# Wider use of the Winograd block product in the input projection, with the weight sums formed by DMA and the signs rearranged to suit

A Trainium2 kernel in Tile, reviewed for correctness before it was run.

## The reference

~~~python
import math
import jax, jax.numpy as jnp
from jax import lax
import numpy as np
D_MODEL = 4096
BATCH = 1
SEQ = 256
DEPTH = 1
N_META = 16
ATTN_HEADS = 16
HEAD_DIM = 128
D_ATTN = ATTN_HEADS * HEAD_DIM
D_CONV = D_MODEL - D_ATTN
CONV_GROUPS = 16
CONV_WIDTH = 3
D_MIX = D_ATTN + D_CONV
D_IN = 4 * D_ATTN + 4 * D_CONV
Q_BLOCK = 128
EPS = 1e-6
kernel_name = "hymba_stickbreak_shortconv_hybrid"
def rmsnorm(x, g):
    xf = x.astype(jnp.float32)
    y = xf * lax.rsqrt(jnp.mean(xf * xf, axis=-1, keepdims=True) + EPS)
    return (y * g.astype(jnp.float32)).astype(x.dtype)
def group_rmsnorm(x, g, groups):
    shp = x.shape
    xf = x.astype(jnp.float32).reshape(shp[:-1] + (groups, shp[-1] // groups))
    y = xf * lax.rsqrt(jnp.mean(xf * xf, axis=-1, keepdims=True) + EPS)
    return (y.reshape(shp) * g.astype(jnp.float32)).astype(x.dtype)
def stick_breaking_attention(q, k, v):
    L = q.shape[2]
    scale = 1.0 / math.sqrt(HEAD_DIM)
    bounds = [(0, min(N_META, L))] + [(s, min(s + Q_BLOCK, L)) for s in range(N_META, L, Q_BLOCK)]
    outs = []
    for q0, q1 in bounds:
        qb = q[:, :, q0:q1].astype(jnp.float32)
        kb = k[:, :, :q1].astype(jnp.float32)
        vb = v[:, :, :q1].astype(jnp.float32)
        z = jnp.einsum('bhqd,bhkd->bhqk', qb, kb) * scale
        t_pos = jnp.arange(q0, q1)[:, None]
        s_pos = jnp.arange(q1)[None, :]
        mask = s_pos < t_pos
        log_beta = jax.nn.log_sigmoid(z)
        log_keep = jnp.where(mask, jax.nn.log_sigmoid(-z), 0.0)
        after = lax.cumsum(log_keep, axis=3, reverse=True) - log_keep
        a = jnp.where(mask, jnp.exp(log_beta + after), 0.0)
        outs.append(jnp.einsum('bhqk,bhkd->bhqd', a, vb))
    return jnp.concatenate(outs, axis=2).astype(v.dtype)
def short_conv(u, w):
    L = u.shape[1]
    up = jnp.pad(u, ((0, 0), (CONV_WIDTH - 1, 0), (0, 0)))
    y = up[:, 0:L] * w[0]
    for i in range(1, CONV_WIDTH):
        y = y + up[:, i:i + L] * w[i]
    return y
def hybrid_layer(x, norm_g, w_in, conv_w, attn_norm_g, conv_norm_g, w_out):
    B, L, _ = x.shape
    h = rmsnorm(x, norm_g)
    p = h @ w_in
    cuts = [D_ATTN, 2 * D_ATTN, 3 * D_ATTN, 4 * D_ATTN,
            4 * D_ATTN + D_CONV, 4 * D_ATTN + 2 * D_CONV, 4 * D_ATTN + 3 * D_CONV]
    q, k, v, g_attn, b_conv, c_conv, h_conv, z_conv = jnp.split(p, cuts, axis=-1)
    def heads(t):
        return t.reshape(B, L, ATTN_HEADS, HEAD_DIM).transpose(0, 2, 1, 3)
    o = stick_breaking_attention(heads(q), heads(k), heads(v))
    o = o.transpose(0, 2, 1, 3).reshape(B, L, D_ATTN)
    o = group_rmsnorm(o * jax.nn.silu(g_attn), attn_norm_g, ATTN_HEADS)
    y = b_conv * short_conv(c_conv * h_conv, conv_w)
    y = group_rmsnorm(y * jax.nn.silu(z_conv), conv_norm_g, CONV_GROUPS)
    return x + jnp.concatenate([o, y], axis=-1) @ w_out
def setup_inputs(seed: int = 0) -> dict:
    key = jax.random.key(seed)
    ks = jax.random.split(key, 10)
    f32 = jnp.float32
    x = jax.random.normal(ks[0], (BATCH, SEQ, D_MODEL), f32)
    meta_tokens = jax.random.normal(ks[1], (N_META, D_MODEL), f32)
    norm_g = 1.0 + 0.01 * jax.random.normal(ks[2], (DEPTH, D_MODEL), f32)
    w_in = jax.random.normal(ks[3], (DEPTH, D_MODEL, D_IN), f32) * (D_MODEL ** -0.5)
    conv_w = jax.random.normal(ks[4], (DEPTH, CONV_WIDTH, D_CONV), f32) * (CONV_WIDTH ** -0.5)
    attn_norm_g = 1.0 + 0.01 * jax.random.normal(ks[5], (DEPTH, D_ATTN), f32)
    conv_norm_g = 1.0 + 0.01 * jax.random.normal(ks[6], (DEPTH, D_CONV), f32)
    w_out = jax.random.normal(ks[7], (DEPTH, D_MIX, D_MODEL), f32) * (D_MIX ** -0.5)
    final_norm_g = 1.0 + 0.01 * jax.random.normal(ks[8], (D_MODEL,), f32)
    return {"x": x, "meta_tokens": meta_tokens, "norm_g": norm_g, "w_in": w_in,
            "conv_w": conv_w, "attn_norm_g": attn_norm_g, "conv_norm_g": conv_norm_g,
            "w_out": w_out, "final_norm_g": final_norm_g}
def reference(x, meta_tokens, norm_g, w_in, conv_w, attn_norm_g, conv_norm_g, w_out, final_norm_g):
    B = x.shape[0]
    meta = jnp.broadcast_to(meta_tokens.astype(x.dtype)[None], (B, N_META, D_MODEL))
    hs = jnp.concatenate([meta, x], axis=1)
    for l in range(DEPTH):
        hs = hybrid_layer(hs, norm_g[l], w_in[l], conv_w[l], attn_norm_g[l],
                          conv_norm_g[l], w_out[l])
    return rmsnorm(hs, final_norm_g)[:, N_META:]
_drawn_inputs = setup_inputs
def setup_inputs(seed=0):
    import zlib
    import numpy as np
    out = dict(_drawn_inputs(seed))
    spreads = {}
    factors = {'norm_g': 4.176, 'attn_norm_g': 8.0, 'conv_norm_g': 8.0, 'final_norm_g': 5.659}
    for name, (base, spread) in spreads.items():
        noise = np.random.default_rng([zlib.crc32(name.encode()), seed]).standard_normal(out[name].shape)
        drawn = base * np.exp(spread * noise) if base else spread * noise
        out[name] = __import__('jax').numpy.asarray(drawn.astype(out[name].dtype))
    for name, factor in factors.items():
        out[name] = (out[name] * factor).astype(out[name].dtype)
    return out
~~~

## The kernel before

This version passed the check below.

~~~python
import math
from contextlib import ExitStack
import concourse.bass as bass
import concourse.tile as tile
from concourse import mybir
from concourse._compat import with_exitstack
F32 = mybir.dt.float32
F32R = mybir.dt.float32r
I32 = mybir.dt.int32
AF = mybir.ActivationFunctionType
ALU = mybir.AluOpType
AX = mybir.AxisListType
P = 128
D = 4096
KC = D // P
SEQ = 256
META = 16
L = SEQ + META
XROW = 320
HEADS = 16
UNITS = 32
UNITS_PER = 16
GROUPS = 8
EPS = 1e-6
ZW = 416
NEG = -1.0e30
SEED = float(0x5F1FFFF9)
NA = 2.38924456
NB = 0.703952253
RS = -0.375 * NB
WARM = 10
LOADS, SPLITS, RING = 8, 5, 6
SJ = (4, 6, 8, 10, 12, 14)
G0, CW0, AG0, CG0, NPAR = 0, 32, 80, 96, 112
@with_exitstack
def kernel_body(ctx, tc, xt, xin, xm, par, fg, w1, w2, out):
    nc = tc.nc
    const = ctx.enter_context(tc.tile_pool(name="const", bufs=1))
    wk = ctx.enter_context(tc.tile_pool(name="wk", bufs=1))
    wp = ctx.enter_context(tc.tile_pool(name="wp", bufs=4))
    wp.tile([P, 8], F32, name="pad_w", bufs=1)
    pp = ctx.enter_context(tc.tile_pool(name="pp", bufs=1, space=bass.MemoryType.PSUM))
    dp = ctx.enter_context(tc.tile_pool(name="dp", bufs=1, space=bass.MemoryType.DRAM))
    turn = [0]
    hd = {}
    def bank(nm, i=None):
        if i is None:
            i = turn[0] % 8 if "w_out" in hd else 4 + turn[0] % 4
            turn[0] += 1
        return pp.tile([P, 512], F32, tag=f"b{i}", name=nm)
    ones = wk.tile([P, P], F32, tag="zl", name="ones")
    nc.vector.memset(ones, 1.0 / P)
    warm = bank("warm")
    for _ in range(WARM):
        nc.tensor.matmul(out=warm[:, :P], lhsT=ones, rhs=ones, start=True, stop=True)
    pt = const.tile([P, NPAR], F32, name="pt")
    nc.sync.dma_start(out=pt, in_=par)
    pieces = []
    ends = {}
    fin = {}
    ms = [("m", g) for g in range(GROUPS - 1)]
    for g in range(GROUPS):
        for j in range(KC // 2):
            pieces += [(q, g, j) for q in ("ABTU" if g and j in SJ else "AB")]
            if g == 0 and 4 <= j < 13:
                pieces.append(("x", j - 4))
        fin[g] = len(pieces) - 1
        for u, b in ((0, 0), (0, 1), (1, 0), (1, 1), (0, 2), (0, 3), (1, 2), (1, 3)):
            for kc in range(4):
                pieces.append(("p", (2 * g + u, b), kc))
            ends.setdefault(g, []).append(len(pieces) - 1)
            if g == GROUPS - 1 and b == 2 + u:
                pieces += ms[2 * u:2 * u + 2]
    n1 = len(pieces)
    for nb in range(9):
        for kc in range(16 if nb < 7 else 8):
            pieces.append(("o", nb, kc))
            if nb == 0 and kc in (5, 6, 8):
                pieces.append(ms[4 + (kc - 4) // 2])
    n = len(pieces)
    where, c1, c2 = {}, 0, 0
    for i, p in enumerate(pieces):
        if p[0] in "pAB":
            where[i] = w1[c1]
            c1 += 1
        elif p[0] == "o":
            where[i] = w2[c2]
            c2 += 1
    mixd = [dp.tile([P, 4, SEQ], F32, name=f"mixd{g}") for g in range(GROUPS - 1)]
    ident = const.tile([P, P], F32, name="ident")
    nc.vector.memset(ident, 0.0)
    nc.gpsimd.affine_select(out=ident, in_=ident, pattern=[[-1, P]], compare_op=ALU.not_equal, fill=1.0,
                            base=0, channel_multiplier=1)
    eight = const.tile([P, META], F32, name="eight")
    nc.vector.memset(eight, 1.0)
    nc.gpsimd.affine_select(out=eight, in_=eight, pattern=[[-8, META]], compare_op=ALU.is_ge, fill=0.0,
                            base=0, channel_multiplier=1)
    nc.gpsimd.affine_select(out=eight, in_=eight, pattern=[[8, META]], compare_op=ALU.is_ge, fill=0.0,
                            base=7, channel_multiplier=-1)
    at = const.tile([P, 4 * P], F32, name="at")
    nc.vector.memset(at[:, :P], 0.0)
    a3 = const.tile([META, P], F32, name="a3")
    nc.vector.memset(a3, 0.0)
    zmask = const.tile([P, L], F32, name="zmask")
    nc.vector.memset(zmask, 0.0)
    nc.gpsimd.affine_select(out=zmask[:, L - P:], in_=zmask[:, L - P:], pattern=[[-1, P]],
                            compare_op=ALU.is_gt, fill=NEG, base=0, channel_multiplier=1)
    one = const.tile([P, 1], F32, name="one")
    nc.vector.memset(one, 1.0)
    half = const.tile([P, 1], F32, name="half")
    nc.vector.memset(half, 0.5)
    rstd = const.tile([P, L], F32, name="rstd")
    rt = const.tile([P, 2], F32, name="rt")
    rq = const.tile([P, 2], F32, name="rq")
    rt2 = const.tile([P, 2], F32, name="rt2")
    fac = const.tile([P, 8], F32, name="fac")
    sq9 = const.tile([P, 9], F32, name="sq9")
    def rsqrt_raw(src, n, eps, x, y, t):
        v = nc.vector
        v.tensor_scalar(out=x, in0=src, scalar1=eps, scalar2=None, op0=ALU.add)
        v.tensor_scalar(out=y.bitcast(I32), in0=x.bitcast(I32), scalar1=-0.5, scalar2=SEED,
                        op0=ALU.mult, op1=ALU.add)
        v.tensor_tensor(out=t, in0=y, in1=y, op=ALU.mult)
        v.tensor_tensor(out=t, in0=t, in1=x, op=ALU.mult)
        v.scalar_tensor_tensor(out=y, in0=t, scalar=-NA, in1=y, op0=ALU.add, op1=ALU.mult)
        v.scalar_tensor_tensor(out=t, in0=y, scalar=NB * NB, in1=y, op0=ALU.mult, op1=ALU.mult)
        v.tensor_tensor(out=t, in0=t, in1=x, op=ALU.mult)
        v.scalar_tensor_tensor(out=t, in0=t, scalar=-10.0 / 3.0, in1=t, op0=ALU.add, op1=ALU.mult)
        v.scalar_tensor_tensor(out=y, in0=t, scalar=5.0, in1=y, op0=ALU.add, op1=ALU.mult)
        return y
    def small(nm):
        return [wk.tile([P, 4], F32, tag=f"sm{i}", name=f"{nm}{i}") for i in range(3)]
    xctx = ExitStack()
    xp = xctx.enter_context(tc.tile_pool(name="xp", bufs=1, side="right"))
    xs = [xp.tile([P, 4, 2, XROW], F32R, name=f"xs{j}") for j in range(8)]
    xp.tile([P, 40], F32, name="pad_x")
    sctx = ExitStack()
    sp = sctx.enter_context(tc.tile_pool(name="sp", bufs=1))
    S = {j: sp.tile([P, 2, 4, P], F32R, name=f"sum{j}") for j in SJ}
    xr = {}
    def load_x(j, parts=1):
        t = wk.tile([P, 2, L], F32, tag="cb" if j % 2 else "cq", name=f"xr{j}")
        for i in range(parts):
            c = slice(2 * i // parts, 2 * (i + 1) // parts)
            nc.sync.dma_start(out=t[:, c, :], in_=xt[:, 2 * j + c.start:2 * j + c.stop, :])
        xr[j] = t
    def prep_x(j, parts=1):
        t = xr.pop(j)
        x = xs[j // 2][:, 2 * (j % 2):2 * (j % 2) + 2, :, :L]
        for i in range(2):
            g = pt[:, G0 + 2 * j + i:G0 + 2 * j + i + 1]
            if i or parts == 2:
                nc.vector.tensor_scalar(out=t[:, i, :], in0=t[:, i, :], scalar1=g, scalar2=None, op0=ALU.mult)
            else:
                nc.scalar.mul(out=t[:, i, :], in_=t[:, i, :], mul=g)
            if parts == 2:
                nc.scalar.copy(out=x[:, i, 0, :], in_=t[:, i, :])
                nc.vector.tensor_tensor(out=x[:, i, 1, :], in0=t[:, i, :], in1=x[:, i, 0, :].bitcast(F32), op=ALU.subtract)
        if parts == 1:
            nc.scalar.copy(out=x[:, :, 0, :], in_=t)
            nc.vector.tensor_tensor(out=x[:, :, 1, :], in0=t, in1=x[:, :, 0, :].bitcast(F32), op=ALU.subtract)
        if j not in SJ:
            return
        a11, a21 = t[:, 0, META:META + P], t[:, 0, META + P:]
        a12, a22 = t[:, 1, META:META + P], t[:, 1, META + P:]
        f = wk.tile([P, 4, P], F32, tag="u2", name=f"sf{j}", bufs=2)
        v = nc.gpsimd
        v.tensor_tensor(out=f[:, 0, :], in0=a21, in1=a22, op=ALU.add)
        v.tensor_tensor(out=f[:, 2, :], in0=a11, in1=a21, op=ALU.subtract)
        v.tensor_tensor(out=f[:, 1, :], in0=f[:, 0, :], in1=a11, op=ALU.subtract)
        v.tensor_tensor(out=f[:, 3, :], in0=a12, in1=f[:, 1, :], op=ALU.subtract)
        nc.scalar.copy(out=S[j][:, 0], in_=f)
        nc.vector.tensor_tensor(out=S[j][:, 1], in0=f, in1=S[j][:, 0].bitcast(F32), op=ALU.subtract)
    mixh, mixl = [], []
    def open_mix(g0):
        if g0 == 0:
            sctx.close()
        mixp = ctx.enter_context(tc.tile_pool(name=f"mixp{g0}", bufs=1))
        mixh.extend(mixp.tile([P, 4, SEQ], F32R, name=f"mixh{g}") for g in range(g0, g0 + 4))
        mixl.extend(mixp.tile([P, 4, SEQ], F32R, name=f"mixl{g}") for g in range(g0, g0 + 4))
    raws, splits, keep = {}, {}, {}
    def load(i):
        p = pieces[i]
        if p[0] in "TU":
            return
        if p[:2] == ("A", 0) and p[2] > 0:
            load_x(p[2])
        t = wp.tile([P, 1024], F32, tag="raw", name=f"raw{i}", bufs=5)
        raws[i] = t
        if p[0] == "x":
            if p[1] < 8:
                r, c = divmod(p[1], 4)
                nc.sync.dma_start(out=t, in_=xin[r * P:(r + 1) * P, c * 1024:(c + 1) * 1024])
            else:
                nc.sync.dma_start(out=t[:, :512], in_=xm)
        elif p[0] == "m":
            nc.sync.dma_start(out=t.rearrange("p (a b) -> p a b", a=4), in_=mixd[p[1]])
        elif i < 2:
            for h in range(2):
                nc.sync.dma_start(out=t[:, 512 * h:512 * h + 512], in_=where[i][:, 512 * h:512 * h + 512])
                if i == 0 and h == 0:
                    nc.sync.dma_start(out=xr[0][:, 1:, :], in_=xt[:, 1:2, :])
        else:
            nc.sync.dma_start(out=t, in_=where[i])
    sums = {}
    def split(i):
        p = pieces[i]
        if p[:2] == ("A", 0):
            prep_x(p[2], 2 if p[2] == 0 else 1)
        parts = 2 if i < 2 else 1
        if p[0] == "x":
            t = raws.pop(i)
            w = 1024 if p[1] < 8 else 512
            nc.scalar.activation(out=t[:, :w], in_=t[:, :w], func=AF.Square, accum_out=sq9[:, p[1]:p[1] + 1])
            return
        if p[0] == "m":
            t = raws.pop(i).rearrange("p (a b) -> p a b", a=4)
            h, lo = mixh[p[1]], mixl[p[1]]
            nc.scalar.copy(out=h, in_=t)
            nc.vector.tensor_tensor(out=lo, in0=t, in1=h.bitcast(F32), op=ALU.subtract)
            return
        t = sums.pop(p) if p[0] in "TU" else raws.pop(i)
        two = p[0] in "AB" and p[1] and p[2] in SJ
        w = 512 if two and p[0] == "B" else 1024
        if i in keep:
            h, lo = keep[i]
        else:
            h = wp.tile([P, 1024], F32R, tag="wh", name=f"wh{i}", bufs=RING)
            lo = wp.tile([P, 1024], F32R, tag="wl", name=f"wl{i}", bufs=RING)
        for q in range(parts):
            c = slice(q * w // parts, (q + 1) * w // parts)
            nc.scalar.copy(out=h[:, c], in_=t[:, c])
            nc.vector.tensor_tensor(out=lo[:, c], in0=t[:, c], in1=h[:, c].bitcast(F32), op=ALU.subtract)
        splits[i] = (h, lo)
        if two and p[0] == "A":
            sums[p] = t
        elif two:
            a = sums.pop(("A",) + p[1:])
            s = wp.tile([P, 1024], F32, tag="tt", name=f"t{i}", bufs=1)
            for q in range(2):
                c = slice(512 * q, 512 * q + 512)
                nc.vector.tensor_tensor(out=s[:, c], in0=a[:, c], in1=t[:, 512:], op=ALU.subtract)
            nc.vector.tensor_tensor(out=a[:, 512:], in0=a[:, 512:], in1=s[:, :512], op=ALU.add)
            nc.vector.tensor_tensor(out=a[:, :512], in0=t[:, :512], in1=a[:, 512:], op=ALU.subtract)
            sums[("T",) + p[1:]], sums[("U",) + p[1:]] = s, a
    psum = {}
    def mm_k(ps, b, k, h, lo):
        x = xs[k // 4][:, k % 4, :, :L]
        s = 0 if b < 2 else META - 2
        o = ps[:, s:L]
        nc.tensor.matmul(out=o, lhsT=h, rhs=x[:, 0, s:], start=k == 0, stop=False)
        nc.tensor.matmul(out=o, lhsT=h, rhs=x[:, 1, s:], start=False, stop=False)
        nc.tensor.matmul(out=o, lhsT=lo, rhs=x[:, 0, s:], start=False, stop=k == KC - 1)
    def mm_p(key, j, a, h, lo):
        o = psum[key]
        last = left[key] == 1
        nc.tensor.matmul(out=o, lhsT=a[1], rhs=h, start=key not in begun, stop=False)
        begun.add(key)
        nc.tensor.matmul(out=o, lhsT=a[0], rhs=h, start=False, stop=False)
        nc.tensor.matmul(out=o, lhsT=a[0], rhs=lo, start=False, stop=last)
        left[key] -= 1
    begun, left = set(), {}
    D11, D12, D21, D22, P1, P5, P7, P6 = range(8)
    def works(i):
        _, g, j = pieces[i]
        lo_, hi_ = slice(0, 512), slice(512, 1024)
        def a(t, kk):
            k = 2 * j + kk
            return [xs[k // 4][:, k % 4, q, META + t * P:META + (t + 1) * P] for q in range(2)]
        if g == 0 or j not in SJ:
            return {"A": ((D11, a(0, 0), lo_), (D21, a(1, 0), lo_), (D12, a(0, 1), hi_), (D22, a(1, 1), hi_)),
                    "B": ((D11, a(0, 1), lo_), (D21, a(1, 1), lo_), (D12, a(0, 0), hi_), (D22, a(1, 0), hi_))}
        def s(q):
            return [S[j][:, 0, q - 1], S[j][:, 1, q - 1]]
        return {"A": ((P1, a(0, 0), lo_), (D12, s(4), hi_)), "B": ((D11, a(0, 1), lo_),),
                "T": ((P5, s(1), lo_), (P7, s(3), hi_)), "U": ((D21, a(1, 1), lo_), (P6, s(2), hi_))}
    for i, p in enumerate(pieces):
        if p[0] in "ABTU":
            for q, _, _ in works(i)[p[0]]:
                left[p[1], q] = left.get((p[1], q), 0) + 1
    def mm_in(i):
        p = pieces[i]
        if p[0] in "xm":
            return
        wh, wl = splits.pop(i)
        if p[0] == "p":
            _, (u, b), kc = p
            if kc == 0:
                psum[u, b, "p"] = bank(f"mm{u}_{b}")
            for kk in range(8):
                c = slice(kk * P, (kk + 1) * P)
                mm_k(psum[u, b, "p"], b, kc * 8 + kk, wh[:, c], wl[:, c])
            return
        for q, st, c in works(i)[p[0]]:
            key = p[1], q
            if key not in begun:
                psum[key] = bank(f"P{q}_{p[1]}", q)
            mm_p(key, p[2], st, wh[:, c], wl[:, c])
    tasks = []
    def later(at, fn, *args):
        tasks.append((at, fn, args))
    def run_tasks(i):
        ready = [t for t in tasks if t[0] <= i]
        for t in ready:
            tasks.remove(t)
        for t in sorted(ready, key=lambda t: t[0]):
            t[1](*t[2])
    V, A, G, T = nc.vector, nc.scalar, nc.gpsimd, nc.tensor
    def finish_stats():
        sst = wk.tile([P, 4], F32, tag="sm3", name="sst")
        V.tensor_reduce(out=sst[:, 0:1], in_=sq9[:, 0:4], axis=AX.X, op=ALU.add)
        V.tensor_reduce(out=sst[:, 1:2], in_=sq9[:, 4:8], axis=AX.X, op=ALU.add)
        V.tensor_copy(out=sst[:, 2:3], in_=sq9[:, 8:9])
        rep = wk.tile([P, 3, P], F32, tag="u2", name="rep", bufs=2)
        for i in range(3):
            V.tensor_scalar(out=rep[:, i, :], in0=ones, scalar1=sst[:, i:i + 1], scalar2=None, op0=ALU.mult)
        ss = bank("ss_x")
        T.matmul(out=ss[:, :META], lhsT=rep[:, 2, :], rhs=eight, start=True, stop=True)
        T.matmul(out=ss[:, META:META + P], lhsT=rep[:, 0, :], rhs=ident, start=True, stop=True)
        T.matmul(out=ss[:, META + P:L], lhsT=rep[:, 1, :], rhs=ident, start=True, stop=True)
        m = wk.tile([P, L], F32, tag="zm", name="xmean")
        V.tensor_scalar(out=m, in0=ss[:, :L], scalar1=1.0 / 32.0, scalar2=None, op0=ALU.mult)
        x, y, t = (wk.tile([P, L], F32, tag=q, name=f"st{q}", bufs=2 if q == "u2" else 1) for q in ("u2", "zl", "kT1"))
        u = rsqrt_raw(m, L, EPS, x, y, t)
        V.tensor_scalar(out=rstd, in0=u, scalar1=RS, scalar2=None, op0=ALU.mult)
        V.tensor_scalar(out=sst[:, :2], in0=sst[:, :2], scalar1=1.0 / D, scalar2=None, op0=ALU.mult)
        u = rsqrt_raw(sst[:, :2], 2, EPS, *(q[:, :2] for q in small("rt")))
        V.tensor_scalar(out=rt, in0=u, scalar1=RS, scalar2=None, op0=ALU.mult)
        V.tensor_scalar(out=rq, in0=rt, scalar1=1.0 / math.sqrt(P), scalar2=None, op0=ALU.mult)
        V.tensor_tensor(out=rt2, in0=rt, in1=rt, op=ALU.mult)
        for q in range(4):
            V.tensor_scalar(out=fac[:, 2 * q:2 * q + 2], in0=rt if q < 2 else rt2, scalar1=RS, scalar2=None,
                            op0=ALU.mult)
    def blocks(dst, src, n):
        d = dst.rearrange("p (c x) -> p c x", c=n)
        s = src.rearrange("p (c x) -> p c x", c=n)
        for i in range(4):
            for j in range(4):
                o = d[32 * j:32 * j + 32, :, 32 * i:32 * i + 32]
                x = s[32 * i:32 * i + 32, :, 32 * j:32 * j + 32]
                if (i + j) % 2:
                    V.tensor_copy(out=o, in_=x)
                else:
                    A.copy(out=o, in_=x)
    cy = {}
    def k_block(u, src):
        kt = wk.tile([P, L], F32, tag=f"kT{u % 2}", name=f"kT{u}")
        V.tensor_tensor(out=kt, in0=src, in1=rstd, op=ALU.mult)
        hd[u, "k"] = kt
    def v_block(u, src, at_):
        vt = wk.tile([P, L + META], F32, tag="vt", name=f"vt{u}")
        G.memset(vt[:, L:L + META], 0.0)
        V.tensor_tensor(out=vt[:, :L], in0=src, in1=rstd, op=ALU.mult)
        def vtrans():
            y = wk.tile([P, 416], F32, tag="zs", name=f"yv{u}")
            V.transpose(out=y[:, :L + META], in_=vt[:, :L + META])
            vv = wk.tile([P, 2 * P], F32, tag=f"vv{u % 2}", name=f"vv{u}")
            blocks(vv, y[:, :2 * P], 2)
            v3 = wk.tile([META, P], F32, tag=f"v3{u % 2}", name=f"v3{u}")
            for i in range(4):
                A.copy(out=v3[:, 32 * i:32 * i + 32], in_=y[32 * i:32 * i + META, 2 * P:2 * P + 32])
            hd[u, "v"] = (vv, v3)
        later(at_, vtrans)
    def c_block(u, src):
        c = wk.tile([P, SEQ + 2], F32, tag="cc", name=f"cc{u}")
        V.tensor_tensor(out=c, in0=src, in1=rstd[:, META - 2:], op=ALU.mult)
        hd[u, "c"] = c
    def h_block(u, src, at_):
        c = hd.pop((u, "c"))
        V.tensor_tensor(out=c, in0=src, in1=c, op=ALU.mult)
        def conv():
            V.tensor_tensor(out=c, in0=c, in1=rstd[:, META - 2:], op=ALU.mult)
            y = wk.tile([P, SEQ], F32, tag=f"cy{u % 2}", name=f"cy{u}")
            w = [pt[:, CW0 + 3 * u + i:CW0 + 3 * u + i + 1] for i in range(3)]
            V.tensor_scalar(out=y, in0=c[:, 0:SEQ], scalar1=w[0], scalar2=None, op0=ALU.mult)
            V.scalar_tensor_tensor(out=y, in0=c[:, 1:SEQ + 1], scalar=w[1], in1=y, op0=ALU.mult, op1=ALU.add)
            V.scalar_tensor_tensor(out=y, in0=c[:, 2:SEQ + 2], scalar=w[2], in1=y, op0=ALU.mult, op1=ALU.add)
            cy[u] = y
        later(at_, conv)
    def plain_block(u, b, e):
        ps = psum.pop((u, b, "p"))
        if b == 0:
            k_block(u, ps[:, :L])
        elif b == 1:
            v_block(u, ps[:, :L], e + 4 if u % 2 == 0 else e + 2)
        elif b == 2:
            c_block(u, ps[:, META - 2:L])
        else:
            h_block(u, ps[:, META - 2:L], e + 1)
    gr = {}
    def evict_sums(g):
        cq = wk.tile([P, 2, 512], F32, tag="cq", name=f"cq{g}")
        cb = wk.tile([P, 2, 512], F32, tag="cb", name=f"cb{g}")
        gr[g] = dict(cq=cq, cb=cb)
        if g == 0:
            return
        p1, p5, p7, p6 = (psum.pop((g, q)) for q in (P1, P5, P7, P6))
        A.copy(out=cq[:, 0], in_=p1)
        V.tensor_tensor(out=cb[:, 0], in0=p6, in1=cq[:, 0], op=ALU.add)
        V.tensor_tensor(out=cq[:, 1], in0=p7, in1=cb[:, 0], op=ALU.add)
        V.scalar_tensor_tensor(out=cb[:, 0], in0=p5, scalar=-1.0, in1=cb[:, 0], op0=ALU.mult, op1=ALU.add)
        V.scalar_tensor_tensor(out=cb[:, 1], in0=p5, scalar=-1.0, in1=cq[:, 1], op0=ALU.mult, op1=ALU.add)
    def evict(g):
        s = gr[g]
        for q, d in ((D11, s["cq"][:, 0]), (D21, s["cq"][:, 1]), (D12, s["cb"][:, 0]), (D22, s["cb"][:, 1])):
            if g:
                V.tensor_tensor(out=d, in0=psum.pop((g, q)), in1=d, op=ALU.add)
            else:
                A.copy(out=d, in_=psum.pop((g, q)))
        for c, q in (("cq", "h"), ("cb", "c")):
            v = s[c].rearrange("p t (u w x) -> p t u w x", u=2, w=2)
            s[q] = v[:, :, :, 0, :], v[:, :, :, 1, :]
    def silu(g, q):
        z = gr[g][q][1]
        s = wk.tile([P, 2, 2, P], F32, tag="u2", name=f"sg{q}{g}", bufs=2)
        for t in range(2):
            A.activation(out=s[:, t], in_=z[:, t], func=AF.Sigmoid, scale=rt[:, t:t + 1])
            G.tensor_tensor(out=z[:, t], in0=z[:, t], in1=s[:, t], op=ALU.mult)
    def conv_out(g):
        bb, z = gr[g]["c"]
        for t in range(2):
            G.tensor_tensor(out=z[:, t], in0=z[:, t], in1=bb[:, t], op=ALU.mult)
            for u in range(2):
                y = cy[2 * g + u].rearrange("p (t x) -> p t x", t=2)
                G.tensor_tensor(out=z[:, t, u], in0=z[:, t, u], in1=y[:, t], op=ALU.mult)
    def norm(g, q):
        y = gr[g][q][1]
        f = 0 if q == "h" else 4
        ss = wk.tile([P, 4], F32, tag="sm3", name=f"ss{q}{g}")
        j = wk.tile([P, P], F32, tag="junk", name=f"j{q}{g}")
        for t in range(2):
            for u in range(2):
                A.activation(out=j, in_=y[:, t, u], func=AF.Square, scale=(rt if q == "h" else rt2)[:, t:t + 1],
                             accum_out=ss[:, 2 * u + t:2 * u + t + 1])
        V.tensor_scalar(out=ss, in0=ss, scalar1=1.0 / P, scalar2=None, op0=ALU.mult)
        r = rsqrt_raw(ss, 4, EPS, *small(f"n{q}{g}_"))
        V.tensor_tensor(out=ss, in0=r, in1=fac[:, f:f + 4], op=ALU.mult)
        for t in range(2):
            for u in range(2):
                A.mul(out=y[:, t, u], in_=y[:, t, u], mul=ss[:, 2 * u + t:2 * u + t + 1])
    def mix_t(g, q, u, o):
        y = gr[g][q][1]
        for t in range(2):
            T.transpose(out=o[:, t * P:(t + 1) * P], in_=y[:, t, u], identity=ident)
    def mix_out(g, q, us, o):
        m0 = 0 if q == "h" else 2
        gc = AG0 if q == "h" else CG0
        for i, u in enumerate(us):
            p = o[:, i * SEQ:(i + 1) * SEQ]
            gn = pt[:, gc + 2 * g + u:gc + 2 * g + u + 1]
            if g < GROUPS - 1:
                m = wk.tile([P, SEQ], F32, tag="u2", name=f"mf{q}{g}_{u}", bufs=2)
                A.mul(out=m, in_=p, mul=gn)
                A.dma_start(out=mixd[g][:, m0 + u, :], in_=m)
            else:
                h, lo = mixh[g][:, m0 + u, :], mixl[g][:, m0 + u, :]
                A.mul(out=h, in_=p, mul=gn)
                V.scalar_tensor_tensor(out=lo, in0=p, scalar=gn, in1=h.bitcast(F32), op0=ALU.mult, op1=ALU.subtract)
    def q_t(g):
        q = gr[g]["h"][0]
        o = bank(f"qT{g}")
        for u in range(2):
            for t in range(2):
                c = (2 * u + t) * P
                T.transpose(out=o[:, c:c + P], in_=q[:, t, u], identity=ident)
        A.copy(out=q, in_=o.rearrange("p (u t x) -> p t u x", u=2, t=2))
    def scores(g, u):
        q = gr[g]["h"][0]
        kt = hd[2 * g + u, "k"]
        z = bank(f"z{g}_{u}")
        T.matmul(out=z[:, :144], lhsT=q[:, 0, u], rhs=kt[:, :144], start=True, stop=True)
        T.matmul(out=z[:, 144:ZW], lhsT=q[:, 1, u], rhs=kt, start=True, stop=True)
        zm = wk.tile([P, 448], F32, tag="zm", name=f"zm{g}_{u}")[:, :ZW]
        V.scalar_tensor_tensor(out=zm[:, :144], in0=z[:, :144], scalar=rq[:, 0:1], in1=zmask[:, P:],
                               op0=ALU.mult, op1=ALU.add)
        V.scalar_tensor_tensor(out=zm[:, 144:], in0=z[:, 144:ZW], scalar=rq[:, 1:2], in1=zmask,
                               op0=ALU.mult, op1=ALU.add)
        l = wk.tile([P, 448], F32, tag="zl", name=f"zl{g}_{u}")[:, :ZW]
        A.activation(out=l, in_=zm, func=AF.Abs)
        A.activation(out=l, in_=l, func=AF.Tanh, scale=0.5)
        A.activation(out=l, in_=l, func=AF.Ln, scale=0.5, bias=half)
        gr[g]["z", u] = zm, l
    def weights(g, u):
        zm, l = gr[g].pop(("z", u))
        s = wk.tile([P, 416], F32, tag="zs", name=f"zs{g}_{u}")
        V.scalar_tensor_tensor(out=s, in0=zm, scalar=0.0, in1=l, op0=ALU.max, op1=ALU.subtract)
        for c, n in ((0, 144), (144, L)):
            V.tensor_tensor_scan(out=l[:, c:c + n][:, ::-1], data0=one.broadcast_to([P, n]),
                                 data1=s[:, c:c + n][:, ::-1], initial=0.0, op0=ALU.mult, op1=ALU.add)
        V.tensor_tensor(out=s, in0=zm, in1=l, op=ALU.subtract)
        za = wk.tile([P, 448], F32, tag="zm", name=f"za{g}_{u}")
        G.memset(za[:, 3 * P:], 0.0)
        a = za[:, P:3 * P].rearrange("p (a b) -> p a b", a=2)
        A.activation(out=a, in_=s[:, :288].rearrange("p (a b) -> p a b", a=2)[:, :, :P], func=AF.Exp)
        A.activation(out=za[:, :P], in_=s[:, 272:400], func=AF.Exp)
        A.activation(out=za[:, 3 * P:3 * P + META], in_=s[:, P:P + META], func=AF.Exp)
        A.activation(out=za[:, 3 * P + 32:3 * P + 32 + META], in_=s[:, 400:], func=AF.Exp)
        gr[g]["za", u] = za
    def trans(g, u):
        za = gr[g].pop(("za", u))
        y = wk.tile([P, 448], F32, tag="zl", name=f"ya{g}_{u}")
        V.transpose(out=y, in_=za)
        blocks(at[:, P:], y[:, :3 * P], 3)
        V.tensor_copy(out=at[:META, P - META:P], in_=y[96:96 + META, 400:416])
        V.tensor_copy(out=a3[:, P - META:], in_=y[96:96 + META, 432:448])
    def po_mm(g, u, o):
        vv, v3 = hd[2 * g + u, "v"]
        T.matmul(out=o[:, :P], lhsT=at[:, 2 * P:3 * P], rhs=vv[:, :P], start=True, stop=False)
        T.matmul(out=o[:, :P], lhsT=at[:, :P], rhs=vv[:, P:], start=False, stop=True)
        T.matmul(out=o[:, P:SEQ], lhsT=at[:, 3 * P:], rhs=vv[:, :P], start=True, stop=False)
        T.matmul(out=o[:, P:SEQ], lhsT=at[:, P:2 * P], rhs=vv[:, P:], start=False, stop=False)
        T.matmul(out=o[:, P:SEQ], lhsT=a3, rhs=v3, start=False, stop=True)
    def po_out(g, u, o):
        gt = gr[g]["h"][1][:, :, u]
        V.tensor_tensor(out=gt, in0=o[:, :SEQ].rearrange("p (t x) -> p t x", t=2), in1=gt, op=ALU.mult)
    def conv_t(us):
        o = bank(f"ct{us[0]}")
        for n, u in enumerate(us):
            for t in range(2):
                T.transpose(out=o[:, n * SEQ + t * P:n * SEQ + (t + 1) * P], in_=cy[u][:, t * P:(t + 1) * P], identity=ident)
        for n, u in enumerate(us):
            A.copy(out=cy[u], in_=o[:, n * SEQ:(n + 1) * SEQ])
    def po(g, u):
        o = bank(f"po{g}_{u}")
        po_mm(g, u, o)
        po_out(g, u, o)
    def mix(g, q):
        o = bank(f"mx{q}{g}")
        for u in range(2):
            mix_t(g, q, u, o[:, u * SEQ:(u + 1) * SEQ])
        mix_out(g, q, (0, 1), o)
    def plan_group(g):
        f = fin[g]
        later(f + 1, silu, g, "h")
        later(f + 1, silu, g, "c")
        later(f + 2, q_t, g)
        for u, z in ((0, f + 6), (1, f + 15)):
            later(z, scores, g, u)
            later(z + 3, weights, g, u)
            later(z + 5, trans, g, u)
            later(z + 8, po, g, u)
        later(f + 25, norm, g, "h")
        later(f + 29 if g < GROUPS - 1 else n1 + 1, mix, g, "h")
        e = ends[g][7]
        later(e + 2, conv_t, (2 * g, 2 * g + 1))
        later(e + 3, conv_out, g)
        later(e + 5, norm, g, "c")
        later(e + 8, mix, g, "c")
    res, fgs, acc, sqs = [], {}, [], []
    def open_tail():
        hd["w_out"] = True
        xctx.close()
        open_mix(4)
        tp = ctx.enter_context(tc.tile_pool(name="tp", bufs=1, side="right"))
        res.extend(tp.tile([P, D], F32, name=f"res{t}") for t in range(2))
        acc.extend(tp.tile([P, 1], F32, name=f"acc{t}") for t in range(2))
        sqs.extend(tp.tile([P, 1], F32, name=f"sq{t}") for t in range(2))
        fgs["pool"] = tp
        for ci in range(n - 8, n - RING):
            keep[ci] = (tp.tile([P, 1024], F32R, name=f"kh{ci}"), tp.tile([P, 1024], F32R, name=f"kl{ci}"))
        tp.tile([P, 24], F32, name="pad_k")
    def cols(nb):
        return (nb * 512, 512) if nb < 7 else (3584 + (nb - 7) * 256, 256)
    def load_res(nb):
        c, w = cols(nb)
        for t in range(2):
            nc.sync.dma_start(out=res[t][:, c:c + w], in_=xin[t * P:(t + 1) * P, c:c + w])
        f = fgs["pool"].tile([P, 512], F32, tag="fg", name=f"fg{nb}", bufs=2)
        nc.sync.dma_start(out=f[:, :w], in_=fg[:, c:c + w].broadcast_to([P, w]))
        fgs[nb] = f
    def mm_out(i, ts):
        _, nb, kc = pieces[i]
        wh, wl = splits[i]
        _, w = cols(nb)
        nm = 1024 // w
        if kc == 0:
            for t in ts:
                psum["o", nb, t] = bank(f"mo{nb}_{t}")
        for t in ts:
            for kk in range(nm):
                m = nm * kc + kk
                h = wh[:, kk * w:(kk + 1) * w]
                lo = wl[:, kk * w:(kk + 1) * w]
                o = psum["o", nb, t][:, :w]
                mh = mixh[m // 4][:, m % 4, t * P:(t + 1) * P]
                ml = mixl[m // 4][:, m % 4, t * P:(t + 1) * P]
                T.matmul(out=o, lhsT=ml, rhs=h, start=m == 0, stop=False)
                T.matmul(out=o, lhsT=mh, rhs=h, start=False, stop=False)
                T.matmul(out=o, lhsT=mh, rhs=lo, start=False, stop=m == UNITS - 1)
    def out_block(nb, t):
        c, w = cols(nb)
        r = res[t][:, c:c + w]
        y = wk.tile([P, 512], F32, tag="u2", name=f"y{nb}_{t}", bufs=2)[:, :w]
        V.tensor_tensor(out=y, in0=psum.pop(("o", nb, t))[:, :w], in1=r, op=ALU.add)
        j = bank(f"junk{nb}_{t}")
        A.activation(out=j[:, :w], in_=y, func=AF.Square, accum_out=sqs[t] if nb else acc[t])
        V.tensor_tensor(out=r, in0=y, in1=fgs[nb][:, :w], op=ALU.mult)
        if 0 < nb < 8:
            V.tensor_tensor(out=acc[t], in0=acc[t], in1=sqs[t], op=ALU.add)
        if nb == 7:
            V.tensor_scalar(out=acc[t], in0=acc[t], scalar1=1.0 / D, scalar2=EPS, op0=ALU.mult, op1=ALU.add)
    def finish(t):
        x, xb, y, ys, u = (const.tile([P, 1], F32, name=f"fin{t}_{i}") for i in range(5))
        v = nc.vector
        v.scalar_tensor_tensor(out=x, in0=sqs[t], scalar=1.0 / D, in1=acc[t], op0=ALU.mult, op1=ALU.add)
        v.tensor_scalar(out=y.bitcast(I32), in0=x.bitcast(I32), scalar1=-0.5, scalar2=SEED,
                        op0=ALU.mult, op1=ALU.add)
        v.tensor_scalar(out=xb, in0=x, scalar1=NB * NB, scalar2=None, op0=ALU.mult)
        v.tensor_scalar(out=u, in0=y, scalar1=y, scalar2=x, op0=ALU.mult, op1=ALU.mult)
        v.tensor_scalar(out=y, in0=u, scalar1=-NA, scalar2=y, op0=ALU.add, op1=ALU.mult)
        v.tensor_scalar(out=u, in0=y, scalar1=y, scalar2=xb, op0=ALU.mult, op1=ALU.mult)
        v.tensor_scalar(out=ys, in0=y, scalar1=RS, scalar2=None, op0=ALU.mult)
        v.tensor_scalar(out=u, in0=u, scalar1=-10.0 / 3.0, scalar2=u, op0=ALU.add, op1=ALU.mult)
        v.tensor_scalar(out=u, in0=u, scalar1=5.0, scalar2=ys, op0=ALU.add, op1=ALU.mult)
        c = 0
        for w, eng in ((256, v), (512, nc.scalar), (1024, v), (1024, nc.scalar), (1280, v)):
            r = res[t][:, c:c + w]
            if eng is v:
                v.tensor_scalar(out=r, in0=r, scalar1=u, scalar2=None, op0=ALU.mult)
            else:
                nc.scalar.mul(out=r, in_=r, mul=u)
            nc.sync.dma_start(out=out[t * P:(t + 1) * P, c:c + w], in_=r)
            c += w
    load_x0 = wk.tile([P, 2, L], F32, tag="cq", name="xr0")
    nc.sync.dma_start(out=load_x0[:, :1, :], in_=xt[:, :1, :])
    xr[0] = load_x0
    loaded, halved = 0, 0
    for g in range(GROUPS):
        plan_group(g)
    tasks.sort(key=lambda t: t[0])
    later(fin[0], finish_stats)
    for i in range(1 - SPLITS, n):
        ahead = min(4, max(0, i - (n - 16) + 5))
        while loaded < min(i + LOADS + ahead + 1, n):
            load(loaded)
            loaded += 1
        while halved < min(i + SPLITS + ahead + 1, n):
            split(halved)
            halved += 1
        if i < 0:
            continue
        p = pieces[i]
        if i < n1:
            mm_in(i)
            if p[0] == "p" and p[2] == 3:
                plain_block(*p[1], i)
            if p[0] == ("U" if p[1] else "B") and p[2] == SJ[-1]:
                evict_sums(p[1])
                if p[1] == GROUPS - 1:
                    open_mix(0)
            if i in fin.values():
                evict(pieces[i][1])
        elif p[0] == "o":
            if not res:
                open_tail()
            _, nb, kc = p
            final = nb == 8
            mm_out(i, (0,) if final else (0, 1))
            if kc == 3:
                load_res(nb)
            if kc == (15 if nb < 7 else 7):
                for t in (0,) if final else (0, 1):
                    out_block(nb, t)
        run_tasks(i)
    assert not tasks
    finish(0)
    for i in range(n - 8, n):
        mm_out(i, (1,))
    out_block(8, 1)
    finish(1)
def _w1(w_in, np):
    w = w_in.reshape(KC, P, 8, HEADS, P).transpose(2, 3, 1, 0, 4)
    q, k, v, g, b, c, h, z = w
    kinds = (k, v, c, h)
    out = []
    for gr in range(GROUPS):
        us = 2 * gr, 2 * gr + 1
        n1 = [t[u] for u in us for t in (q, g)]
        n2 = [t[u] for u in us for t in (b, z)]
        for j in range(KC // 2):
            k1, k2 = 2 * j, 2 * j + 1
            out.append(np.concatenate([t[:, k1] for t in n1] + [t[:, k2] for t in n2], axis=1))
            out.append(np.concatenate([t[:, k2] for t in n1] + [t[:, k1] for t in n2], axis=1))
        for u, kind in ((0, 0), (0, 1), (1, 0), (1, 1), (0, 2), (0, 3), (1, 2), (1, 3)):
            for kc in range(4):
                out.append(kinds[kind][us[u]][:, 8 * kc:8 * kc + 8].reshape(P, 1024))
    return np.ascontiguousarray(np.stack(out))
def kernel(**inputs):
    import numpy as np
    import concourse.bacc as bacc
    from concourse.bass_utils import run_bass_kernel_spmd
    x = np.ascontiguousarray(np.asarray(inputs["x"])[0])
    meta = np.asarray(inputs["meta_tokens"])
    w_in = np.asarray(inputs["w_in"])[0]
    w_out = np.asarray(inputs["w_out"])[0]
    xt = np.concatenate([meta, x], axis=0).T.reshape(KC, P, L).transpose(1, 0, 2)
    w1 = _w1(w_in, np)
    w = w_out.reshape(2, GROUPS, 2, P, D).transpose(1, 0, 2, 3, 4).reshape(UNITS, P, D)
    wide = w[:, :, :3584].reshape(16, 2, P, 7, 512).transpose(3, 0, 2, 1, 4).reshape(112, P, 1024)
    thin = w[:, :, 3584:].reshape(8, 4, P, 2, 256).transpose(3, 0, 2, 1, 4).reshape(16, P, 1024)
    w2 = np.concatenate([wide, thin], axis=0)
    par = np.concatenate([
        np.asarray(inputs["norm_g"])[0].reshape(KC, P).T,
        np.asarray(inputs["conv_w"])[0].reshape(3, HEADS, P).transpose(2, 1, 0).reshape(P, 48),
        np.asarray(inputs["attn_norm_g"])[0].reshape(HEADS, P).T,
        np.asarray(inputs["conv_norm_g"])[0].reshape(HEADS, P).T,
    ], axis=1)
    arrays = {
        "xt": np.ascontiguousarray(xt),
        "xin": x,
        "xm": np.ascontiguousarray(meta.reshape(P, 512)),
        "par": np.ascontiguousarray(par),
        "fg": np.ascontiguousarray(np.asarray(inputs["final_norm_g"]).reshape(1, D)),
        "w1": w1,
        "w2": w2,
    }
    nc = bacc.Bacc("TRN2", target_bir_lowering=False, num_devices=1, dynamic_dma_scratch_size=256)
    args = [nc.dram_tensor(n, a.shape, mybir.dt.from_np(a.dtype), kind="ExternalInput").ap()
            for n, a in arrays.items()]
    o = nc.dram_tensor("out", (SEQ, D), F32, kind="ExternalOutput").ap()
    with tile.TileContext(nc) as tc:
        kernel_body(tc, *args, o)
    r = run_bass_kernel_spmd(nc, [arrays], core_ids=[0])
    return r.results[0]["out"].reshape(1, SEQ, D)
~~~

## The change

The seven-product block scheme for the q, gate, b and z projections is applied to eight K-block pairs instead of six, which removes more TensorE work. The two first-level weight sums move off VectorE: a sync DMA broadcasts the b12 half into a double-buffered tile, and a gpsimd DMA adds the A piece onto it. A DMA can add but not subtract, so the signs of the activation sums, the second-level weight sums and the PSUM recombination are changed to need only b11+b12 and b22+b12.

~~~diff
--- before.py
+++ after.py
@@ -29,9 +29,9 @@
 NB = 0.703952253
 RS = -0.375 * NB
 WARM = 10
 LOADS, SPLITS, RING = 8, 5, 6
-SJ = (4, 6, 8, 10, 12, 14)
+SJ = (4, 5, 7, 8, 10, 11, 13, 14)
 G0, CW0, AG0, CG0, NPAR = 0, 32, 80, 96, 112
 @with_exitstack
 def kernel_body(ctx, tc, xt, xin, xm, par, fg, w1, w2, out):
     nc = tc.nc
@@ -164,12 +164,12 @@
         a11, a21 = t[:, 0, META:META + P], t[:, 0, META + P:]
         a12, a22 = t[:, 1, META:META + P], t[:, 1, META + P:]
         f = wk.tile([P, 4, P], F32, tag="u2", name=f"sf{j}", bufs=2)
         v = nc.gpsimd
-        v.tensor_tensor(out=f[:, 0, :], in0=a21, in1=a22, op=ALU.add)
+        v.tensor_tensor(out=f[:, 0, :], in0=a21, in1=a22, op=ALU.subtract)
         v.tensor_tensor(out=f[:, 2, :], in0=a11, in1=a21, op=ALU.subtract)
         v.tensor_tensor(out=f[:, 1, :], in0=f[:, 0, :], in1=a11, op=ALU.subtract)
-        v.tensor_tensor(out=f[:, 3, :], in0=a12, in1=f[:, 1, :], op=ALU.subtract)
+        v.tensor_tensor(out=f[:, 3, :], in0=a12, in1=f[:, 1, :], op=ALU.add)
         nc.scalar.copy(out=S[j][:, 0], in_=f)
         nc.vector.tensor_tensor(out=S[j][:, 1], in0=f, in1=S[j][:, 0].bitcast(F32), op=ALU.subtract)
     mixh, mixl = [], []
     def open_mix(g0):
@@ -180,9 +180,17 @@
         mixl.extend(mixp.tile([P, 4, SEQ], F32R, name=f"mixl{g}") for g in range(g0, g0 + 4))
     raws, splits, keep = {}, {}, {}
     def load(i):
         p = pieces[i]
-        if p[0] in "TU":
+        if p[0] == "U":
+            return
+        if p[0] == "T":
+            ab = where[i - 2], where[i - 1]
+            s = wp.tile([P, 1024], F32, tag="tt", name=f"t{i}", bufs=2)
+            nc.sync.dma_start(out=s.rearrange("p (a b) -> p a b", a=2),
+                              in_=ab[1][:, 512:].unsqueeze(1).broadcast_to([P, 2, 512]))
+            nc.gpsimd.dma_start(out=s, in_=ab[0], accum_op=ALU.add)
+            sums[p] = s
             return
         if p[:2] == ("A", 0) and p[2] > 0:
             load_x(p[2])
         t = wp.tile([P, 1024], F32, tag="raw", name=f"raw{i}", bufs=5)
@@ -235,15 +243,12 @@
         if two and p[0] == "A":
             sums[p] = t
         elif two:
             a = sums.pop(("A",) + p[1:])
-            s = wp.tile([P, 1024], F32, tag="tt", name=f"t{i}", bufs=1)
-            for q in range(2):
-                c = slice(512 * q, 512 * q + 512)
-                nc.vector.tensor_tensor(out=s[:, c], in0=a[:, c], in1=t[:, 512:], op=ALU.subtract)
+            s = sums[("T",) + p[1:]]
             nc.vector.tensor_tensor(out=a[:, 512:], in0=a[:, 512:], in1=s[:, :512], op=ALU.add)
-            nc.vector.tensor_tensor(out=a[:, :512], in0=t[:, :512], in1=a[:, 512:], op=ALU.subtract)
-            sums[("T",) + p[1:]], sums[("U",) + p[1:]] = s, a
+            nc.vector.tensor_tensor(out=a[:, :512], in0=t[:, :512], in1=a[:, 512:], op=ALU.add)
+            sums[("U",) + p[1:]] = a
     psum = {}
     def mm_k(ps, b, k, h, lo):
         x = xs[k // 4][:, k % 4, :, :L]
         s = 0 if b < 2 else META - 2
@@ -397,10 +402,10 @@
         p1, p5, p7, p6 = (psum.pop((g, q)) for q in (P1, P5, P7, P6))
         A.copy(out=cq[:, 0], in_=p1)
         V.tensor_tensor(out=cb[:, 0], in0=p6, in1=cq[:, 0], op=ALU.add)
         V.tensor_tensor(out=cq[:, 1], in0=p7, in1=cb[:, 0], op=ALU.add)
-        V.scalar_tensor_tensor(out=cb[:, 0], in0=p5, scalar=-1.0, in1=cb[:, 0], op0=ALU.mult, op1=ALU.add)
-        V.scalar_tensor_tensor(out=cb[:, 1], in0=p5, scalar=-1.0, in1=cq[:, 1], op0=ALU.mult, op1=ALU.add)
+        V.tensor_tensor(out=cb[:, 0], in0=p5, in1=cb[:, 0], op=ALU.subtract)
+        V.tensor_tensor(out=cb[:, 1], in0=p5, in1=cq[:, 1], op=ALU.subtract)
     def evict(g):
         s = gr[g]
         for q, d in ((D11, s["cq"][:, 0]), (D21, s["cq"][:, 1]), (D12, s["cb"][:, 0]), (D22, s["cb"][:, 1])):
             if g:
~~~

## The check

The check is the build for the chip, then a run in the instruction-level simulator with its race detector on. The run must end, and the outputs must be finite and agree with the reference within bounds. The ways it can end:

A. it passes
B. a data race: two accesses to the same memory (SBUF, PSUM or DRAM) that nothing orders, a PSUM bank conflict among them
C. a semaphore race: a wait that different increments can meet, or an increment or clear that is not ordered with a wait and can change what the wait sees
D. deadlock or hang: instructions wait on each other for ever, whether the build finds the cycle, the simulator stops, or the run times out
E. NaN or inf turns up in an output or on the way
F. wrong values: finite, but they differ from the reference by more than the check allows
G. a read of memory that was never written or still holds another tile's data, or an access out of bounds
H. the build refuses the kernel: no space, an operand or instruction that the hardware rules do not allow, or a check of the builder such as low-precision accumulation
I. the chip stops the program with an error

## The review, before the run

**Algebra.** Pieces are A = [b11|b22] and B = [b21|b12]. The new scheme is Winograd on a12, a22, b12 and b21 with their signs flipped, which yields c11, −c12, c21, −c22.
- The tile `s` becomes [b11+b12 | b22+b12]. S1 = a21−a22, S2 = S1−a11, S3 = a11−a21, and the fourth sum is a12+S2.
- With p5 = S1(b11+b12), c12 = p5 − (P1+P6) + (a12+S2)b22 and c22 = p5 − U3. These match the two new `ALU.subtract` lines, operand order included.
- D21 adds a22·(b21+T2) to U3, which is c21. The signs are consistent, and `_w1` needs no change.

**Indices.** In "ABTU" order, `where[i - 2], where[i - 1]` are A and B. `split(B)` reads `sums[("T",)+p[1:]]` before T is split. Loads run to i+8 and splits to i+5, so `load(T)` has always been traced. Only `split(T)` pops the entry.

**Ordering on `tt`.** The sync write, the gpsimd accumulate and the VectorE and ScalarE reads all go through one tile, so Tile orders them. The accumulate therefore waits for the broadcast to complete.

**Slots.** A `raw` slot is held from load(A) to split(U). One pair holds at most two slots, its A and B, which leaves three for other pieces. `tt` frees in piece order. No cycle found.

**PSUM.** `SJ[0]` is 4 and `SJ[-1]` is 14, as before, so the P banks open and drain at the same points. D22 still gets j = 0, 1, 2, 3, 6, 9, 12, 15, and `left` is recomputed from `works`.

**SBUF space.** Two things grow: `S` from 24576 to 32768 bytes per partition, and `tt` from one slot to two (+4096). The `S` growth costs nothing at the peak, because `open_mix(0)` replaces `sp` with a 32768-byte pool. The `tt` growth stays for the whole kernel, because `wp` closes only with `ctx`.

Bytes per partition, small tiles rounded to 32:
- const: 6336, including ten `fin` tiles.
- wk: 27680 (zl, zm, zs 5248; cb, cq 8192; u2 4096; kT 2176; vt 1152; vv 2048; v3 1024; cc 1056; cy 2048; junk 512; sm 128).
- wp: raw 20480 + wh 24576 + wl 24576 + tt 8192 + pad 32 = 77856 (73760 before).
- xp: 82080.

While `xp` and the first mix pool are live, the total is 6336 + 27680 + 77856 + 82080 + 32768 = 226720.

In the tail, `open_tail` closes `xp` but opens the second mix pool and `tp`. The mix pools are 65536. `tp` is res 32768 + keep 16384 + fg 4096 + small 128 + pad 96 = 53472. The total is 6336 + 27680 + 77856 + 65536 + 53472 = **230880**. Before the change it was 226784.

The Trainium skill's SBUF page gives 224 KiB active per partition, 229376 bytes, from which descriptor scratch is also taken. `dynamic_dma_scratch_size=256` leaves about 229120. The old tail fitted with some 2.3 KB spare, and the new one is about 1.7 KB over. With no rounding at all the sum is about 230244, still above 229376. Nothing else shrank: raw stays 5, RING 6, and `keep` still holds two pieces.

**DMA scratch.** The earlier kernel issued no gpsimd DMA, so 256 bytes of scratch cost nothing. `nc.gpsimd.dma_start(..., accum_op=ALU.add)` is software-generated, and its descriptors live in that carveout. With 128 rows over 16 engines, a transfer needs about nine 16-byte descriptors per engine and side. If 256 bytes means 16 entries per engine, one transfer fits and two in flight do not. This is a second reason for a build refusal. Enlarging the scratch would worsen the space shortage.

**Numerics.** The sums are fp32 with hi/lo splits, and two more block pairs add little error.

Least trust: `tag="tt", ..., bufs=2` against the tail pools opened in `open_tail`.

A 0.09, B 0.03, C 0.01, D 0.03, E 0.005, F 0.02, G 0.01, H 0.80, I 0.005

Forecast: H

## The result

The version was refused by the build.

~~~text
ValueError: Not enough space for pool "tp" with 52.21875 kb per partition, max_allocated=0 in MemoryType.SB. There was 50.34375 kb per partition left
  Pool allocated at kernel.py:559
  line 727, in kernel: kernel_body(tc, *args, o)
~~~

## The repair

A later version passed the same check. Against the failing version:

~~~diff
--- before.py
+++ after.py
@@ -181,16 +181,14 @@
     raws, splits, keep = {}, {}, {}
     def load(i):
         p = pieces[i]
-        if p[0] == "U":
+        if p[0] in "TU":
             return
-        if p[0] == "T":
-            ab = where[i - 2], where[i - 1]
+        if p[0] == "A" and p[1] and p[2] in SJ:
             s = wp.tile([P, 1024], F32, tag="tt", name=f"t{i}", bufs=2)
             nc.sync.dma_start(out=s.rearrange("p (a b) -> p a b", a=2),
-                              in_=ab[1][:, 512:].unsqueeze(1).broadcast_to([P, 2, 512]))
-            nc.gpsimd.dma_start(out=s, in_=ab[0], accum_op=ALU.add)
-            sums[p] = s
-            return
+                              in_=where[i + 1][:, 512:].unsqueeze(1).broadcast_to([P, 2, 512]))
+            nc.gpsimd.dma_start(out=s, in_=where[i], accum_op=ALU.add)
+            sums[("T",) + p[1:]] = s
         if p[:2] == ("A", 0) and p[2] > 0:
             load_x(p[2])
         t = wp.tile([P, 1024], F32, tag="raw", name=f"raw{i}", bufs=5)
@@ -240,13 +238,12 @@
             nc.scalar.copy(out=h[:, c], in_=t[:, c])
             nc.vector.tensor_tensor(out=lo[:, c], in0=t[:, c], in1=h[:, c].bitcast(F32), op=ALU.subtract)
         splits[i] = (h, lo)
-        if two and p[0] == "A":
+        if two:
             sums[p] = t
-        elif two:
-            a = sums.pop(("A",) + p[1:])
-            s = sums[("T",) + p[1:]]
-            nc.vector.tensor_tensor(out=a[:, 512:], in0=a[:, 512:], in1=s[:, :512], op=ALU.add)
-            nc.vector.tensor_tensor(out=a[:, :512], in0=t[:, :512], in1=a[:, 512:], op=ALU.add)
+        elif p[0] == "T":
+            a, b = sums.pop(("A",) + p[1:]), sums.pop(("B",) + p[1:])
+            nc.vector.tensor_tensor(out=a[:, 512:], in0=a[:, 512:], in1=t[:, :512], op=ALU.add)
+            nc.vector.tensor_tensor(out=a[:, :512], in0=b[:, :512], in1=a[:, 512:], op=ALU.add)
             sums[("U",) + p[1:]] = a
     psum = {}
     def mm_k(ps, b, k, h, lo):
@@ -570,7 +567,7 @@
         c, w = cols(nb)
         for t in range(2):
             nc.sync.dma_start(out=res[t][:, c:c + w], in_=xin[t * P:(t + 1) * P, c:c + w])
-        f = fgs["pool"].tile([P, 512], F32, tag="fg", name=f"fg{nb}", bufs=2)
+        f = wp.tile([P, 1024], F32, tag="tt", name=f"fg{nb}", bufs=2)
         nc.sync.dma_start(out=f[:, :w], in_=fg[:, c:c + w].broadcast_to([P, w]))
         fgs[nb] = f
     def mm_out(i, ts):
@@ -719,7 +716,7 @@
         "w1": w1,
         "w2": w2,
     }
-    nc = bacc.Bacc("TRN2", target_bir_lowering=False, num_devices=1, dynamic_dma_scratch_size=256)
+    nc = bacc.Bacc("TRN2", target_bir_lowering=False, num_devices=1, dynamic_dma_scratch_size=1024)
     args = [nc.dram_tensor(n, a.shape, mybir.dt.from_np(a.dtype), kind="ExternalInput").ap()
             for n, a in arrays.items()]
     o = nc.dram_tensor("out", (SEQ, D), F32, kind="ExternalOutput").ap()
~~~

## Which parts matter

Each of these was run through the same check:

- the repair without its part at lines 184 to 193 (from `if p[0] == "U":`) of the failing version: passed the check
- the repair without its part at lines 243 to 249 (from `if two and p[0] == "A":`) of the failing version: passed the check
- only the part of the repair at lines 573 to 573 (from `f = fgs["pool"].tile([P, 512], F32, tag="fg", name=f"fg{nb}", bufs=2)`) of the failing version: was refused by the build ("ValueError: This dma_start needs 17 read and 9 write descriptors per DMA engine (16 in use): one per contiguous run of the last dimension (two reads per run, because it accumulates), plus one for the semaphore. On the nc.gpsimd queue each engine's descriptor ring holds 15 (dynamic_dma_scratch_size / 16 - 1). Split it into several dma_starts, or make the runs longer. Too many descriptors (out, then in_) for APs t83_2236 and w1 with shapes [128, 1024] and [128, 1024]; aps [[1024, 128], [1, 1024]] and [[1024, 128], [1, 1024]] /   Generated at kernel.py:191 ")
- the repair without its part at lines 722 to 722 (from `nc = bacc.Bacc("TRN2", target_bir_lowering=False, num_devices=1, dynam`) of the failing version: was refused by the build ("ValueError: This dma_start needs 17 read and 9 write descriptors per DMA engine (16 in use): one per contiguous run of the last dimension (two reads per run, because it accumulates), plus one for the semaphore. On the nc.gpsimd queue each engine's descriptor ring holds 15 (dynamic_dma_scratch_size / 16 - 1). Split it into several dma_starts, or make the runs longer. Too many descriptors (out, then in_) for APs t81_2184 and w1 with shapes [128, 1024] and [128, 1024]; aps [[1024, 128], [1, 1024]] and [[1024, 128], [1, 1024]] /   Generated at kernel.py:190 ")
- only the part of the repair at lines 184 to 193 (from `if p[0] == "U":`) of the failing version: was refused by the build, as before
- only the part of the repair at lines 243 to 249 (from `if two and p[0] == "A":`) of the failing version: was refused by the build, as before

## Why

**The fault.** In the tail the kernel asks for more SBUF per partition than is left. The change makes the `tt` tag double: `tag="tt", name=f"t{i}", bufs=2` instead of `bufs=1`. One slot is 1024 fp32, so this adds 4096 bytes to `wp`. That pool stays open to the end of the kernel, so its cost is still there when the tail pools open.

**Order of events.** When the first "o" piece is reached, `open_tail` runs `xctx.close()`, opens the second mix pool with `open_mix(4)`, and then opens `tp`. The review counts `tp` at 53472 bytes: 32768 for `res`, 16384 for `keep`, 4096 for `fg`, 224 for small tiles and pad. That is exactly the tool's 52.21875 kb.

The tool had 50.34375 kb left, which is 51552 bytes. The shortfall is 1920 bytes. With one `tt` slot, 55648 bytes would have been left, and `tp` would have fitted with 2176 to spare.

The larger `SJ` is not the cause. The `S` tiles grow to 32768 bytes, but `open_mix(0)` closes their pool and puts one of 32768 bytes in its place. That pool was placed without complaint.

**The second fault, hidden behind the first.** The `nc.gpsimd.dma_start(out=s, in_=ab[0], accum_op=ALU.add)` needs more descriptors than its ring holds. 128 rows over 16 engines give 8 runs per engine. Each run takes two reads because the DMA accumulates, so the need is 2·8 + 1 = 17 reads and 8 + 1 = 9 writes. With `dynamic_dma_scratch_size=256` the ring holds 256/16 − 1 = 15.

The named tile, `t83_2236`, is the first such transfer. Group 0 has 32 A/B, 9 x and 32 p pieces, so group 1 starts at piece 73. Four pairs of two bring it to 81, and pair j = 4 is A 81, B 82, T 83. That DMA is traced long before `open_tail`, yet the space message came first, so the descriptor check must be made later.

**What the repair does.**
- The line `f = wp.tile([P, 1024], F32, tag="tt", name=f"fg{nb}", bufs=2)` puts the `fg` tiles in the two `tt` slots, which no "T" piece needs any more in the tail. `tp` falls by 4096 bytes to 49376, below the 51552 left. Alone, this part removes the space message and uncovers the descriptor refusal.
- `dynamic_dma_scratch_size=1024` gives a ring of 63 entries by the tool's formula. Without it the build is refused over descriptors.
- The two parts in `load` and `split` have no bearing on either refusal. Without either one the kernel still passes, and alone each is refused as before. They issue the sum DMAs at the A piece and delay the VectorE sums to the T piece.

Both needed lines are cures: one lowers the real footprint, the other gives the ring real room.

**Not settled.** The review's total and the tool's figure differ by 160 bytes of capacity. The scratch line by itself is not run, nor is the repair without its `fg` line, so the need for that line rests on the arithmetic above. No run pairs just the two needed lines, though each of the other two parts was shown dispensable singly.

## On a chip

The kernel could not be placed on the chip either: by the review's count the tail needs 230880 bytes per partition, and the Trainium skill's SBUF page gives 229376 active before the descriptor scratch is taken out. For the hidden fault, the skill's page on debugging hangs lists too many descriptors for the Pool queue's carveout as a cause of hangs. No chip run is shown for either.

## The review in hindsight

The review was right, and for the right reason. The deciding step was to add up the pools live in the tail instead of stopping at the first mix pool: "The `tt` growth stays for the whole kernel, because `wp` closes only with `ctx`." Its 53472 bytes for `tp` equals the tool's figure, and its overshoot of about 1.7 KB is close to the real 1920 bytes.

There is one real flaw, in the scratch paragraph: "a transfer needs about nine 16-byte descriptors per engine and side", and from that, "one transfer fits and two in flight do not". Nine is right only for the write side. The line carries `accum_op=ALU.add`, so each run also reads its destination, which makes 8 · 2 + 1 = 17 reads against a ring of 15. A single transfer is already too much. The review named a refusal there as a second possibility but treated it as depending on how many transfers overlap, when it is certain.

Its sign algebra and its finding that the traced order of `load` and `split` is safe agree with the runs. The repair keeps the signs, and a version with the failing `load` part kept passed.

## What to carry to other kernels

When a change adds a slot to a long-lived pool, add up every pool that is open at each later pool opening, not only where the new slot is used. A buffer whose work is over by then can lend its slots to a late tile, as `tt` did for `fg`. When a kernel gets its first gpsimd DMA, count descriptors per engine against the scratch ring, and count two reads per contiguous run if the DMA accumulates, plus one descriptor for the semaphore. One build refusal can hide another, so check the second budget even when the first already fails.
